# A change to a kernel

A Trainium2 kernel in raw Bass. Each change is traced through the code before it is run; then its result is given, and at the end why.

## The inputs

From the reference program:

~~~python
D_MODEL = 1024
BATCH = 1
SEQ = 256
DEPTH = 2
GRID_W = 64
CTX_LEN = 256
HEAD_DIM = 64
ATTN_WIDTH = D_MODEL // 2
N_Q_HEADS = ATTN_WIDTH // HEAD_DIM
N_KV_HEADS = N_Q_HEADS // 4
GQA_GROUP = N_Q_HEADS // N_KV_HEADS
KV_WIDTH = N_KV_HEADS * HEAD_DIM
POOL_WINDOWS = (2, 4, 8, 16)
N_POOL_GROUPS = len(POOL_WINDOWS)
POOL_WIDTH = D_MODEL // 4
POOL_GROUP = POOL_WIDTH // N_POOL_GROUPS
N_FOURIER_GROUPS = 4
FOURIER_WIDTH = D_MODEL // 4
FOURIER_GROUP = FOURIER_WIDTH // N_FOURIER_GROUPS
MIX_WIDTH = ATTN_WIDTH + POOL_WIDTH + FOURIER_WIDTH
Q_END = ATTN_WIDTH
K_END = Q_END + KV_WIDTH
KV_END = K_END + KV_WIDTH
POOL_END = KV_END + POOL_WIDTH
IN_WIDTH = POOL_END + FOURIER_WIDTH
D_FF = -(-8 * D_MODEL // (3 * 256)) * 256
Q_BLOCK = 128
ROPE_THETA = 10000.0
EPS = 1e-6
DEPTH_2 = 1
D_MIX = D_MODEL
D_ATT = D_MIX // 2
ATT_HEAD_DIM = 64
ATT_HEADS = D_ATT // ATT_HEAD_DIM
D_MLSTM = D_MIX - D_ATT
MLSTM_HEADS = 4
MLSTM_HEAD_DIM = D_MLSTM // MLSTM_HEADS
def setup_inputs(seed=0):
    out = dict(first_inputs(seed))
    for name, value in second_inputs(seed + 1).items():
        if name != "x":
            out[name + "_2"] = value
    return out
def setup_inputs(seed=0):
    import zlib
    import numpy as np
    out = dict(_drawn_inputs(seed))
    spreads = {}
    factors = {'b_ada': 2.732,
     'g_mix': 4.772,
     'g_ffn': 2.847,
     'q_gain': 8.0,
     'k_gain': 8.0,
     'pool_scale': 6.508,
     'b_ada_2': 3.596,
     'norm1_g_2': 8.0,
     'conv_b_2': 64.0,
     'attn_out_g_2': 8.0,
     'mlstm_out_g_2': 8.0,
     'norm2_g_2': 8.0,
     'b_rg_2': 8.0,
     'b_re_2': 34.337,
     'norm_f_g_2': 8.755}
    for name, (base, spread) in spreads.items():
        noise = np.random.default_rng([zlib.crc32(name.encode()), seed]).standard_normal(out[name].shape)
        drawn = base * np.exp(spread * noise) if base else spread * noise
        out[name] = jnp.asarray(drawn.astype(out[name].dtype))
    for name, factor in factors.items():
        out[name] = (out[name] * factor).astype(out[name].dtype)
    return out
~~~

## The kernel

This version passes the check below. Parts that the changes do not touch are left out, as marked.

~~~python
import numpy as np
import concourse.bass as bass
from concourse import mybir
F32 = mybir.dt.float32
F32R = mybir.dt.float32r
BF16 = mybir.dt.bfloat16
I32 = mybir.dt.int32
U32 = mybir.dt.uint32
ALU = mybir.AluOpType
ACT = mybir.ActivationFunctionType
AX = mybir.AxisListType
D = 1024
KT = 8
NEG = -1.0e30
EPS = 1e-6
HALF = 11
# ... lines 17 to 23 left out
V_N1, V_N2, V_NF, V_CW, V_CB, V_AG, V_MG = 56, 64, 72, 80, 112, 120, 124
# ... lines 25 to 27 left out
S_ID, S_BD, S_COS, S_SIN = 0, 128, 256, 512
S_END = 768
B_R2, B_TRI, B_TRIT, B_SLT, B_IOTA, B_FREQ, B_MOD, B_PICK, B_PMOD = 0, 128, 384, 512, 640, 896, 897, 1025, 1281
B_END = 1282
def constants():
# ... lines 33 to 78 left out
    res[:, S_COS:S_SIN] = np.cos(ang)
    res[:, S_SIN:S_END] = np.sin(ang)
# ... lines 81 to 86 stand in the diff
    two[:, B_IOTA:B_FREQ] = np.arange(256)
    two[:, B_PMOD] = i % CAP
# ... lines 89 to 95 left out
KB = 1024
BASE = 16512
SLOTS = 8
# ... lines 99 to 101 left out
        self.slot, self.landed, self.fill, self.used, self.after = slot, landed, fill, None, None
class Ring:
    def __init__(self, n):
        self.n, self.i, self.held, self.counts, self.inside, self.loads = n, 0, set(), [0] * n, [None] * n, []
    def plan(self, fill, hold=False, parts=1):
        while self.i % self.n in self.held:
            self.i += 1
        k = self.i % self.n
        self.i += 1
        if hold:
            self.held.add(k)
        self.counts[k] += 16 * parts
        load = Load(k, self.counts[k], fill)
        load.after, self.inside[k] = self.inside[k], load
        self.loads.append(load)
        return load
class Tile:
    def __init__(self, parts, n, N, pair=None):
        self.parts, self.n, self.N, self.out, self.pair, self.bank, self.after = parts, n, N, None, pair, None, None
def fm(ap, k):
    return ap.rearrange("p (k n) -> p k n", k=k)
def block_program(nc, A):
    def sem(name):
        return nc.alloc_semaphore(name)
    def at(name, shape, dt, off):
        return nc.alloc_sbuf_tensor_at(name, shape, dt, offset=BASE + off)
    oX, oH, oG, oR, oZ, oS, oW = 0, 16 * KB, 48 * KB, 92 * KB, 156 * KB, 176 * KB, 176 * KB + 9888
    o2 = oG + 16 * KB
    XT = at("XT", [128, KT, 512], F32, oX)
    HH = at("HH", [128, KT, 512], F32R, oH)
    HL = at("HL", [128, KT, 512], F32R, oH + 16 * KB)
    GH = at("GH", [128, HALF, 512], F32R, oG)
    GL = at("GL", [128, HALF, 512], F32R, oG + 22 * KB)
    R = [at(f"R{i}", [128, 2048], F32, oR + 8 * KB * i) for i in range(SLOTS)]
    WH = [at(f"WH{i}", [128, HALF, 128], F32R, oW + i * 11264) for i in range(2)]
    WL = [at(f"WL{i}", [128, HALF, 128], F32R, oW + i * 11264 + 5632) for i in range(2)]
    QT = at("QT", [128, 4, 512], F32, oZ)
# ... lines 139 to 141 left out
    RES = at("RES", [128, S_END], F32, oS)
    ONES = at("ONES", [128, 128], F32, oS + 3072)
    VEC = at("VEC", [128, 304], F32, oS + 3584)
# ... lines 145 to 147 left out
    ST = at("ST", [128, 48], F32, oS + 8640)
    EB = at("EB", [128, 8], F32, oS + 8832)
# ... lines 150 to 152 left out
    ZT = [at(f"ZT{i}", [128, 512], F32, oG + 2 * KB * i) for i in range(3)]
    HSQ = [at(f"HSQ{q}", [128, 512], F32, oG + 6 * KB + 2 * KB * q) for q in range(5)]
    RSQ = at("RSQ", [128, 512], F32, oG + 22 * KB)
    RSK = at("RSK", [32, 512], F32, oG + 24 * KB)
# ... lines 157 to 163 left out
    M2H = at("M2H", [128, 8, 256], F32R, oG)
    M2L = at("M2L", [128, 8, 256], F32R, oG + 8 * KB)
    QKM = at("QKM", [128, 8, 259], F32, o2)
    QK2 = at("QK2", [128, 8, 256], F32, o2 + 8320)
# ... lines 168 to 174 stand in the diff
    POSI = at("POSI", [128, 256], I32, oZ + 11 * KB)
    QA = at("QA", [128, 4, 256], F32, oZ)
# ... lines 177 to 179 left out
    OM = at("OM", [128, 4, 256], F32, oZ + 16 * KB)
    ZU = [XT[:, 0, 256:512], at("ZU1", [128, 256], F32, oG + 2 * KB)[:, :]]
# ... lines 182 to 187 stand in the diff
    QW = at("QW", [128, 4, 128], F32, oZ + 8 * KB)
    KW = at("KW", [128, 4, 128], F32, oZ + 10 * KB)
    CN = at("CN", [128, 4, 129], F32, oG + 4 * KB)
    HN = at("HN", [128, 4, 2, 128], F32, oG + 12 * KB)
    DN = at("DN", [128, 4, 256], F32, o2)
    JK = XT[:, 0, 256:512]
    AO = [XT[:, 1 + p, 256:512] for p in range(4)]
# ... lines 195 to 209 left out
    SLOT = [at(f"SLOT{i}", [128, 2, 256], F32, oH + 16 * KB + 2 * KB * i) for i in range(2)]
    SB_T = [at(f"SBT{i}", [128, 256], F32, oH + 20 * KB + KB * i) for i in range(3)]
    U = [at(f"U{i}", [128, 256], F32, oH + 23 * KB + KB * i) for i in range(2)]
    SIL = at("SIL", [128, 4, 32], F32, oH + 25 * KB)
    HT = [at(f"HT{i}", [128, 4, 32], F32, oH + 26 * KB + 512 * i) for i in range(2)]
    Y = [at(f"Y{i}", [128, 256], F32, oH + 27 * KB + KB * i) for i in range(2)]
    ZERO = at("ZERO", [128, 512], BF16, oH + 30 * KB)
    SS = at("SS", [128, 2, 4], F32, oH + 29 * KB)
    RS = at("RS", [128, 2], F32, oH + 29 * KB + 64)
    JUNK = [at(f"JUNK{i}", [128, 256], F32, oH + 16 * KB + KB * i) for i in range(8)]
    OUT = at("OUT", [128, 2, 1024], F32, oR + 24 * KB)
    PS = [nc.alloc_psum_tensor(f"ps{i}", [128, 512], F32) for i in range(8)]
    ident = RES[:, S_ID:S_BD]
    bd = RES[:, S_BD:S_COS]
# ... lines 224 to 227 left out
    d_res, d_vec, d_wp, d_two, d_wr, d_out = (sem(n) for n in ("d_res", "d_vec", "d_wp", "d_two", "d_wr", "d_out"))
# ... lines 229 to 232 left out
    s_wh, s_wl, s_mm, s_xr = (sem(n) for n in ("s_wh", "s_wl", "s_mm", "s_xr"))
    s_evi, s_ztr, s_z = (sem(n) for n in ("s_evi", "s_ztr", "s_z"))
    s_hsq, s_hnm, s_hln, s_hex, s_hnd, s_rp, s_rope = (
        sem(n) for n in ("s_hsq", "s_hnm", "s_hln", "s_hex", "s_hnd", "s_rp", "s_rope"))
    s_sco, s_max, s_ex, s_rcp, s_nrm, s_tn, s_pt, s_pv = (
# ... lines 238 to 240 left out
    s_tab, s_cs, s_cv, s_cvs, s_gt, s_ao, s_m2h, s_m2l, s_mla, s_mld, s_mlp = (
        sem(n) for n in ("s_tab", "s_cs", "s_cv", "s_cvs", "s_gt", "s_ao", "s_m2h", "s_m2l", "s_mla", "s_mld", "s_mlp"))
    s_rtp, s_rta, s_rtd, s_zero, s_close, s_g2, s_rs, d_nf = (
        sem(n) for n in ("s_rtp", "s_rta", "s_rtd", "s_zero", "s_close", "s_g2", "s_rs", "d_nf"))
    s_mc, s_mn, s_num, s_hq, s_hr, s_hf, s_mt = (sem(n) for n in ("s_mc", "s_mn", "s_num", "s_hq", "s_hr", "s_hf", "s_mt"))
    s_cvt, s_warm, s_wd = sem("s_cvt"), sem("s_warm"), sem("s_wd")
    s_kq, s_hbc, s_hpk = sem("s_kq"), sem("s_hbc"), sem("s_hpk")
    s_ints, s_join, s_fsq, s_fr, s_fo = (sem(n) for n in ("s_ints", "s_join", "s_fsq", "s_fr", "s_fo"))
    ring = Ring(SLOTS)
# ... lines 250 to 269 left out
        return ring.plan(fill, parts=3)
# ... lines 271 to 282 left out
    def plan_tiles(src, cols, N, fill=0, each=8):
# ... lines 284 to 297 left out
        load = ring.plan(fill, parts=2)
        for x in range(2):
            tiles.append(Tile([(load, 128 * x, 8)], 128, N, pair=x))
        load.used = (s_wl, len(tiles))
    tok = [token_load("x"), token_load("ctx")]
    for load in tok:
        load.used = (s_xt, 8)
    plan_ada(8)
    consts, first_of = [], {}
    for i in range(2):
        N = 512 if i == 0 else 256
# ... lines 309 to 322 left out
        for load in consts[i]:
# ... lines 324 to 330 left out
        ring.held = set()
        for half in range(2):
# ... lines 333 to 344 left out
            for c in range(4):
                pair = [(down_load(A["w_down"][i], HALF * half + k0, kn, 256 * c), kn) for k0, kn in ((0, 6), (6, 5))]
                for j in range(2):
                    tiles.append(Tile([(load, 128 * j, kn) for load, kn in pair], 128, N))
# ... lines 349 to 359 stand in the diff
        if name == "g":
# ... lines 361 to 367 left out
        load.used = (s_wl, len(tiles))
# ... lines 369 to 375 stand in the diff
        for j in range(10):
            tiles[first_of["in", i] + j].out = (s_evi, 10 * i + j + 1)
    XR = {("out", 0): 0, ("down", 0, 0): 16, ("down", 0, 1): 32, ("out", 1): 48, ("down", 1, 0): 56, ("down", 1, 1): 64,
          "out2": 72}
    for key, n0 in XR.items():
# ... lines 381 to 405 left out
        tile.after = last_in.get(tile.bank)
# ... lines 407 to 409 left out
    def bank_of(t):
        return PS[tiles[t].bank]
    def rows(ap, pattern, **kw):
        return ap.rearrange(pattern, **kw)
    one, two = "(a p) -> a p", "l (a p) -> (l a) p"
# ... lines 415 to 428 left out
        for dst, src in vector_rows[odd::2]:
# ... lines 430 to 474 left out
        load, k = ada[a], a % 8
# ... lines 476 to 490 left out
        elif b in (5, 8):
# ... lines 492 to 504 left out
        which, c = b // 3, 16 * (b % 3)
        col = (V_BADA + 48 * which if which < 2 else V_BADA2) + c
        mod = MOD[:, which, c:c + 16, :].rearrange("p (g j) r -> p g j r", g=4)
        bias = VEC[:, col:col + 16].rearrange("p (g j) -> p g j", g=4).unsqueeze(3).to_broadcast([128, 4, 4, 3])
# ... lines 509 to 533 left out
    def pe_sum(e, n, k, N):
        e.wait_ge(s_sqd if k % 2 else s_sqa, 4 * n + k // 2 + 1)
        e.matmul(PS[5][:, 0:N], ONES[:, :], TMP[k % 4][:, 0:N], start=(k == 0), stop=(k == KT - 1)).then_inc(s_sum, 1)
# ... lines 537 to 546 left out
    def act_norm(e, n, N, pooled, cols, shift, dst=None):
# ... lines 548 to 564 left out
    def dve_norm(e, n, N, scale, split=True, t0=None):
# ... lines 566 to 599 left out
    IN_ROOMS = more_rooms("WI", oG + 22 * KB, oG + 30 * KB)
    GU_ROOMS = more_rooms("WG", oG + 14 * KB, oG + 36 * KB)
# ... lines 602 to 621 stand in the diff
            n_dve += 1
# ... lines 623 to 626 left out
    def views(t, k0, load, col, K, room):
# ... lines 628 to 631 left out
        if tile.pair is None:
            ncol = load_cols(load, K)
            return fm(R[load.slot][:, 0:K * ncol], K)[:, :, col:col + tile.n], room[:, k0:k0 + K, 0:tile.n]
# ... lines 635 to 640 stand in the diff
        e.wait_ge(d_ring[load.slot], load.landed)
        w, H = views(t, 0, load, col, K, room[t][0])
        e.tensor_copy(H, w).then_inc(s_wd, 1)
    def act_split(e, t):
        if t == first_third:
            e.wait_ge(*third.after.used)
        if room[t][2]:
            e.wait_ge(s_mm, room[t][2])
        k0 = 0
        for load, col, K in tiles[t].parts:
# ... lines 651 to 658 left out
        for load, col, K in tiles[t].parts:
# ... lines 660 to 671 left out
    bank_free = {}
    def pe_tile(e, t, xh, xl, ready, mid=None):
        tile, b = tiles[t], bank_of(t)
        n, N = tile.n, tile.N
# ... lines 676 to 713 left out
    def pe_linear(e, t0, n, xh, xl, ready, after=None, mid=None):
        for j in range(n):
            if t0 not in fours:
                pe_tile(e, t0 + j, xh, xl, ready if j == 0 else None)
            elif j == 0:
                pe_four(e, t0, xh, xl, ready)
            elif j >= 4:
                pe_tile(e, t0 + j, xh, xl, None, None if mid is None else lambda: mid(j))
            if after is not None:
                after(j)
    def linear(split, e, t0, n, after=None, begun=0, then=None):
        for t in range(t0 + begun, t0 + 1):
            split(e, t)
        done = max(begun, 1)
        for j in range(n):
# ... lines 729 to 741 stand in the diff
        linear(act_split, e, t0, n, after, begun, then)
    def dve_linear(e, t0, n, after=None, begun=0, then=None):
# ... lines 744 to 748 left out
    def dve_residual(e, t, key, i, j, gate, streams):
        e.wait_ge(s_mm, t + 1)
        for s in range(streams):
            sl = slice(256 * s, 256 * s + 256)
# ... lines 753 to 755 left out
    def late(j, add):
        if j:
            add(j - 1)
        if j == KT - 1:
            add(j)
# ... lines 761 to 763 left out
    def act_in(e, i, j):
        t = first_of["in", i] + j
        N = tiles[t].N
        e.wait_ge(s_mm, t + 1)
        if j == 0:
            dst = KTr[:, 0:N]
        elif j in ROW_OF:
# ... lines 771 to 773 left out
            dst = ZT[z % 3][:, 0:N]
        else:
            dst = QT[:, j - 2, 0:N]
# ... lines 777 to 797 left out
        src, n = head_job(i, q)
# ... lines 799 to 809 left out
        root, sums = (RSQ[:, 0:n], PS[4][:, 0:n]) if queries else (RSK[:, :], PS[5][0:32, :])
        c = 4 * i + 2 * queries
        e.wait_ge(s_hnm, 2 * i + 1 + queries)
        e.activation(root, sums, ACT.Ln, bias=EB[0:128 if queries else 32, 0:1], scale=1.0 / 64).then_inc(s_kq, 1)
        e.wait_ge(s_kq, c + 1)
        e.activation(root, root, ACT.Exp, scale=-0.5).then_inc(s_kq, 1)
# ... lines 816 to 839 left out
        src, n = head_job(i, q)
# ... lines 841 to 855 left out
    def dve_rope(e, r, dst, straight, turned, cos, sin, a):
        e.tensor_tensor(a[:, 0:256], turned, sin, ALU.mult).then_inc(s_rope, 1)
        e.tensor_tensor(dst, straight, cos, ALU.mult).then_inc(s_rope, 1)
        e.wait_ge(s_rope, 3 * r + 2)
        e.tensor_tensor(dst, dst, a[:, 0:256], ALU.add).then_inc(s_rope, 1)
# ... lines 861 to 1012 left out
        A, s = steps[x - 2]
# ... lines 1014 to 1089 left out
    def dve_divide2(e, s):
# ... lines 1091 to 1095 left out
        for g in range(2):
            v = 48 + 2 * s + g
            e.wait_ge(s_rcp, v + 1)
# ... lines 1099 to 1106 stand in the diff
            for j in range(a + 1):
                last = e.transpose(PS[6][:, 256 * g + 128 * j:256 * g + 128 * j + 128], P2[v % 4][:, 128 * j:128 * j + 128], ident)
            last.then_inc(s_tn, 1)
    def act_turned2(e, s):
# ... lines 1111 to 1114 left out
        for g in range(2):
            e.activation(PT2[g][:, 0:a + 1, 128 * a:128 * a + 128], PS[6][:, 256 * g:256 * g + n].rearrange("p (j n) -> p j n", n=128),
# ... lines 1117 to 1123 stand in the diff
            for j in range(n):
                for g in range(2):
# ... lines 1126 to 1130 left out
    def act_out2(e, m):
        e.wait_ge(s_pv, 24 + 2 * m + 2)
        e.activation(AO[m], PS[7][:, 0:256], ACT.Copy).then_inc(s_ao, 1)
    def pool_squares_a(e):
        for m in range(4):
            e.wait_ge(s_ao, m + 1)
            e.tensor_tensor(SQ[m // 2][:, 256 * (m % 2):256 * (m % 2) + 256], AO[m], AO[m], ALU.mult).then_inc(s_hsq, 1)
    def pe_sums_a(e):
# ... lines 1139 to 1158 stand in the diff
            e.wait_ge(s_gl, o - 2)
        if scale is None:
            e.tensor_copy(t[:, 0:256], bank[:, 0:256]).then_inc(s_ot, 1)
        else:
            e.tensor_scalar(t[:, 0:256], bank[:, 0:256], scale, None, ALU.mult).then_inc(s_ot, 1)
# ... lines 1164 to 1166 left out
    def dve_out(e, o, bank, m, lo, scale=None):
# ... lines 1168 to 1192 left out
        for o, (S, x) in enumerate(MIX[i]):
# ... lines 1194 to 1223 left out
        for o, (S, x) in enumerate(MIX[i]):
# ... lines 1225 to 1235 left out
        for o, (S, x) in enumerate(MIX[i]):
# ... lines 1237 to 1247 left out
        N, g = tiles[t].N, 11 * (2 * i + half) + m
# ... lines 1249 to 1261 left out
        N, g = tiles[t].N, 11 * (2 * i + half) + m
# ... lines 1263 to 1286 left out
        N = 512 if i == 0 else 256
# ... lines 1288 to 1291 left out
        def sums(n, key):
            def after(j):
                fills = GAP.get(n, ()) if j == KT - 1 else ()
                for a in fills[0:2]:
                    pe_fill(e, a)
                late(j, lambda k: pe_sum(e, n, k, N))
                for a in fills[2:]:
                    pe_fill(e, a)
            return after
# ... lines 1301 to 1310 left out
        N, ns = (512, 2) if i == 0 else (256, 1)
        t0 = first_of["in", i]
# ... lines 1313 to 1322 left out
        def sums(n, key):
            def add(k):
                if k % 2 == 0:
                    x_done(e, key, k, ns)
                act_square(e, n, k, N)
            return add
# ... lines 1329 to 1344 left out
    def dve_layer(e, i):
        N, ns = (512, 2) if i == 0 else (256, 1)
        t0 = first_of["in", i]
# ... lines 1348 to 1354 left out
        def residual(key, gate, n=None):
# ... lines 1356 to 1359 left out
            def after(j):
# ... lines 1361 to 1384 left out
    def pool_second(e):
# ... lines 1386 to 1400 stand in the diff
        e.wait_ge(s_tab, 2)
# ... lines 1402 to 1408 left out
        for q, (c, src) in enumerate(((c1, ang), (c2, rr), (c3, rr))):
# ... lines 1410 to 1427 left out
    def act_copy2(e, j):
# ... lines 1429 to 1431 left out
        e.wait_ge(s_mm, t + 1)
        src = bank_of(t)[:, 0:256]
        if name == "qa":
            e.activation(QA[:, m, :], src, ACT.Copy, scale=0.125).then_inc(s_evi, 1)
        elif name == "ka":
            e.activation(KA[:, m, :], src, ACT.Copy).then_inc(s_evi, 1)
# ... lines 1438 to 1445 stand in the diff
            n, c = conv_of[j]
            e.activation(QKM[:, c, 3:259], src, ACT.Copy).then_inc(s_cv, 1)
            e.activation(QK2[:, c, :], src, ACT.Identity, bias=VEC[:, V_CB + c:V_CB + c + 1],
                         scale=VEC[:, V_CW + 24 + c:V_CW + 24 + c + 1]).then_inc(s_cv, 1)
# ... lines 1450 to 1459 left out
    def act_silu2(e, h):
        e.wait_ge(s_cvt, 6 * h + 6)
        for c in (h, 4 + h):
            e.activation(QK2[:, c, :], QK2[:, c, :], ACT.Silu).then_inc(s_cvs, 1)
# ... lines 1464 to 1476 stand in the diff
        e.wait_ge(s_ztr, 10 + q + 1)
# ... lines 1478 to 1496 stand in the diff
        e.wait_ge(s_cs, 2)
# ... lines 1498 to 1504 stand in the diff
            pe_gate_columns(e)
# ... lines 1506 to 1510 left out
        if 0 <= j - 11 < 8:
# ... lines 1512 to 1523 stand in the diff
            pe_state(e, STAGE2.index(j))
        if j in STAGE3:
            pe_heads(e, STAGE3.index(j))
    def act_in2_end(e, j):
# ... lines 1528 to 1530 left out
        if 0 <= j - 11 < 8:
# ... lines 1532 to 1545 stand in the diff
            act_silu2(e, 0)
# ... lines 1547 to 1558 stand in the diff
    def dve_in2_end(e, j):
        if j == 5:
# ... lines 1561 to 1602 stand in the diff
        e.wait_ge(*done)
        e.activation(M2H[:, m, :], src, ACT.Copy).then_inc(s_m2h, 1)
    def dve_mixed2(e, m, src):
        e.wait_ge(s_m2h, m + 1)
        e.tensor_tensor(M2L[:, m, :], src, M2H[:, m, :].bitcast(F32), ALU.subtract).then_inc(s_m2l, 1)
    ab, cum, mm_ = (XT[0:4, 5 + j, 256:512] for j in range(3))
    lf, bb, em, nm, wi = ab, GI[:, :], GF[:, :], ab, cum
    def act_gates(e):
        e.wait_ge(s_gt, 2)
        e.activation(ab, GF[:, :], ACT.Abs).then_inc(s_mla, 1)
        e.wait_ge(s_mla, 1)
        e.activation(ab, ab, ACT.Exp, scale=-1.0).then_inc(s_mla, 1)
        e.wait_ge(s_mla, 2)
        e.activation(ab, ab, ACT.Ln, bias=ONES[0:4, 0:1]).then_inc(s_mla, 1)
    def act_gate_exps(e):
        e.wait_ge(s_mld, 9)
# ... lines 1619 to 1629 stand in the diff
    def act_head_squares(e, h):
        e.wait_ge(s_num, 5 * h + 5)
        if h:
            e.wait_ge(s_hq, 2 * h)
# ... lines 1634 to 1644 stand in the diff
        e.wait_ge(s_mla, 3)
        e.scalar_tensor_tensor(lf, GF[:, :], 0.0, ab, ALU.min, ALU.subtract).then_inc(s_mld, 1)
        e.wait_ge(s_mld, 1)
        for c in range(2):
            sl = slice(128 * c, 128 * c + 128)
            e.tensor_tensor_scan(cum[:, sl], ones4, lf[:, sl], 0.0, ALU.mult, ALU.add).then_inc(s_mld, 1)
    def dve_gate_scan(e):
        e.wait_ge(s_mld, 3)
        e.tensor_tensor(bb, GI[:, :], cum, ALU.subtract).then_inc(s_mld, 1)
        e.wait_ge(s_mld, 4)
        e.tensor_tensor_scan(mm_[:, 0:128], bb[:, 0:128], bb[:, 0:128], 0.0, ALU.max, ALU.max).then_inc(s_mld, 1)
        e.wait_ge(s_mld, 5)
        e.tensor_tensor(S1[:, :], cum[:, 127:128], mm_[:, 127:128], ALU.add).then_inc(s_mld, 1)
    def dve_gate_rest(e):
        e.wait_ge(s_mld, 6)
        e.tensor_tensor_scan(mm_[:, 128:256], bb[:, 128:256], bb[:, 128:256], S1[:, 0:1], ALU.max, ALU.max).then_inc(s_mld, 1)
        e.wait_ge(s_mld, 7)
        e.tensor_scalar(nm, mm_, -1.0, None, ALU.mult).then_inc(s_mld, 1)
        e.tensor_tensor(em, cum, mm_, ALU.add).then_inc(s_mld, 1)
    def dve_gate_columns(e):
# ... lines 1665 to 1679 stand in the diff
    def dve_heads(e, h):
        d, bound = ST[:, 2 * h:2 * h + 2], BC[:, 8:16].rearrange("p (c h) -> p c h", c=2)[:, :, h]
        e.wait_ge(s_mn, h + 1)
        e.tensor_tensor(d, PS[5][:, 256:258], bound, ALU.max).then_inc(s_num, 1)
        e.wait_ge(s_num, 5 * h + 1)
        e.scalar_tensor_tensor(d, PS[5][:, 256:258], -1.0, d, ALU.mult, ALU.max).then_inc(s_num, 1)
        e.wait_ge(s_num, 5 * h + 2)
        e.reciprocal(d, d).then_inc(s_num, 1)
        e.wait_ge(s_num, 5 * h + 3)
        for c in range(2):
# ... lines 1690 to 1707 stand in the diff
        last.then_inc(s_mlp, 1)
    def pe_decay(e):
        e.wait_ge(s_mld, 8)
# ... lines 1711 to 1721 left out
    def pe_weighted(e, h):
        e.wait_ge(*((s_mld, 12 + 3 * h) if h else (s_ao, 4)))
        e.wait_ge(s_cvs, 2 * h + 2)
        for c in range(2):
            sl = slice(128 * c, 128 * c + 128)
            last = e.matmul(PS[7][:, sl], QK2[:, 4 + h, sl], QK2[:, h, sl], start=True, stop=True)
        last.then_inc(s_mlp, 1)
# ... lines 1729 to 1743 stand in the diff
            if c:
                e.matmul(PS[5][:, sl], QW[:, h, :], CN[:, h, 0:128], start=False, stop=True)
        for c in range(2):
            sl = slice(128 * c, 128 * c + 128)
# ... lines 1748 to 1751 left out
    def pe_head_turn(e, h):
        e.wait_ge(s_hf, 2 * h + 2)
        for c in range(2):
            last = e.transpose(PS[TURN_BANK[h]][:, 128 * c:128 * c + 128], HN[:, h, c, :], ident)
        last.then_inc(s_mt, 1)
    def mixed2(k):
        return (s_m2l, k + 1)
# ... lines 1759 to 1780 stand in the diff
            if k % 2 == 0:
                x_done(e, "out2", k, 1)
# ... lines 1783 to 1786 left out
    def dve_second(e):
        dve_norm(e, 4, 256, one_scale(4, 8, V_N1), t0=first_of["in2"])
# ... lines 1789 to 1803 stand in the diff
        def add(k):
# ... lines 1805 to 1807 left out
        def after(j):
# ... lines 1809 to 1811 left out
        dve_norm(e, 5, 256, one_scale(5, 32, V_N2), split=False)
# ... lines 1813 to 1840 left out
    LOADS = 6
    def expert_view(b, j):
        src = w_src[(0, 1, 0, 1, 2, 2)[j]]
# ... lines 1844 to 1848 left out
        src, kn = expert_view(b, j)
        load = ring.plan(lambda e, k: e.dma_start(fm(R[k][:, :], kn), src).then_inc(d_ring[k], 16))
        load.used = (X0.used, LOADS * b + j + 1)
# ... lines 1852 to 2055 left out
        S, g = SLOT[B % 2], X.base // BATCH + B
# ... lines 2057 to 2083 left out
        slot, count, value = X.rooms[LOADS * b + j]
# ... lines 2085 to 2352 left out
~~~

## The check

Each version is built for the chip and then run in the instruction-level simulator with its race detector on. The run must end, and the outputs must be finite and agree with the reference within bounds. A version can fail by a data race, a semaphore race, a deadlock, NaN or inf, wrong values, a read of memory that it has not written, or a refusal by the build. The simulator fills memory that was never written with NaN and refuses most reads of bytes that still belong to an earlier tile.

## Change 1, to the kernel above

~~~diff
--- before.py
+++ after.py
@@ -81,6 +81,7 @@
     two = np.zeros((128, B_END))
     i = np.arange(128)
     two[:, B_R2:B_TRI] = r2.T
+    two[:, B_TRI:B_TRI + 128] = i[:, None] % 32 == 16 * (i[None, :] // 64)
     two[:, B_TRI + 128:B_TRIT] = np.where(i[None, :] <= i[:, None], 0, NEG)
     two[:, B_TRIT:B_SLT] = np.where(i[:, None] <= i[None, :], 0, NEG)
     two[:, B_SLT:B_IOTA] = i[:, None] < i[None, :]
@@ -168,7 +169,6 @@
     TWO = at("TWO", [128, B_END], F32, o2 + 16512)
     GI = at("GI", [4, 256], F32, o2 + 23712)
     GF = at("GF", [4, 256], F32, o2 + 24736)
-    BG = at("BG", [4, 2], F32, o2 + 25760)
     SEL = at("SEL", [4, 4, 128], F32, o2 + 25792)
     BC = at("BC", [128, 16], F32, o2 + 27840)
     S1 = at("S1", [4, 1], F32, o2 + 27904)
@@ -182,6 +182,7 @@
     RT2 = [at(f"RTA{j}", [128, 256], F32, oG + KB * j) for j in range(2)]
     P2 = [at(f"PB{j}", [128, 256], F32, oG + (4 + j) * KB) for j in range(4)]
     PT2 = [at(f"PTB{j}", [128, 2, 256], F32, oG + (8 + 2 * j) * KB) for j in range(2)]
+    RSA = at("RSA", [128, 256], F32, oG + 7 * KB)
     SQ = [at(f"SQ{j}", [128, 512], F32, oG + (12 + 2 * j) * KB) for j in range(2)]
     WT = at("WT", [128, 4, 256], F32, oZ)
     SWt = at("SWt", [128, 4, 256], F32, oZ + 4 * KB)
@@ -349,11 +350,9 @@
                     for load, _ in pair:
                         load.used = (s_wl, len(tiles))
     first_of["in2"] = len(tiles)
-    pieces = [("qa", m) for m in range(4)] + [("ka", m) for m in range(4)] + [("va", m) for m in range(4)] + [("g", 0)]
-    for h in range(4):
-        pieces += [(n, h) for n in ("q", "v", "k")]
-    pieces += [("o", h) for h in range(4)]
-    third = ring.plan(None, hold=True, parts=0)
+    pieces = [("qa", m) for m in range(4)] + [("g", 0)] + [(n, m) for n in ("ka", "va", "v") for m in range(4)]
+    pieces += [(n, h) for h in range(4) for n in ("q", "k")] + [("o", h) for h in range(4)]
+    third, fourth = (ring.plan(None, hold=True, parts=0) for _ in range(2))
     column_of = {"qa": 0, "ka": 512, "va": 1024, "q": 1536, "k": 2048, "v": 2560, "o": 3072}
     halves = {}
     for j, (name, m) in enumerate(pieces):
@@ -369,7 +368,8 @@
     N_IN2 = len(pieces)
     first_of["out2"] = len(tiles)
     plan_tiles(A["w_out_2"][0], [128 * m for m in range(8)], 256)
-    third.used = (s_mm, first_of["out2"] + 3)
+    third.used = (s_mm, first_of["out2"])
+    fourth.used = (s_mm, first_of["out2"] + 3)
     ring.held = set()
     N_TILES = len(tiles)
     for i in range(2):
@@ -602,20 +602,25 @@
     IN2_ROOMS = more_rooms("WJ", oG + 8 * KB, oG + 16 * KB)
     fours = {first_of["in", 0]: IN_ROOMS, first_of["in", 1]: IN_ROOMS, first_of["gu", 0, 0]: GU_ROOMS,
              first_of["gu", 1, 0]: GU_ROOMS, first_of["in2"]: IN2_ROOMS}
-    W3 = (at("W3H", [128, 8, 128], F32R, oR + 8 * KB * third.slot), at("W3L", [128, 8, 128], F32R, oR + 8 * KB * third.slot + 4 * KB))
-    fours[first_of["out2"]] = [None, (at("WOH", [128, 8, 128], F32R, oH), at("WOL", [128, 8, 128], F32R, oH + 4 * KB))]
-    in_turn = [(WH[0], WL[0]), (WH[1], WL[1]), W3]
+    def held(tag, load):
+        return [at(f"{tag}{x}", [128, 8, 128], F32R, oR + 8 * KB * load.slot + 4 * KB * y) for y, x in enumerate("HL")]
+    OUT2_ROOMS = [held("WQ", fourth)] + [[at(f"WO{j}{x}", [128, 8, 128], F32R, oH + 8 * KB * j + 4 * KB * y)
+                                          for y, x in enumerate("HL")] for j in range(4)]
+    in_turn = [(WH[0], WL[0]), (WH[1], WL[1]), held("WP", third)]
     room, x, users = {}, 0, [0, 0, 0]
-    first_third = first_of["in2"] + 4
+    first_third, t2 = first_of["in2"] + 5, first_of["out2"]
+    fours[t2] = OUT2_ROOMS
     for t in range(N_TILES):
         t0 = t - 2 if t - 2 in fours else t - 3 if t - 3 in fours else None
-        if t0 is not None and fours[t0][t - t0 - 2] is not None:
+        if t2 + 2 <= t < t2 + 7:
+            room[t] = (*OUT2_ROOMS[t - t2 - 2], t2 if t > t2 + 2 else 0)
+        elif t0 is not None:
             room[t] = (*fours[t0][t - t0 - 2], t0)
-            continue
-        x = 2 if t == first_third else x % (3 if first_third < t < first_of["out2"] + 3 else 2)
-        room[t] = (*in_turn[x], users[x])
-        users[x] = t + 1
-        x += 1
+        else:
+            x = 2 if t == first_third else x % (3 if first_third < t < t2 else 2)
+            room[t] = (*in_turn[x], users[x])
+            users[x] = t + 1
+            x += 1
     high, n_act, n_dve = {}, 0, 0
     for t in range(N_TILES):
         if t - 2 in fours or t - 3 in fours:
@@ -635,6 +640,8 @@
         return (R[load.slot][:, :].rearrange("p (k h n) -> p k h n", k=8, h=2)[:, :, :, 64 * tile.pair:64 * tile.pair + 64],
                 room[:, 0:8, :].rearrange("p k (h n) -> p k h n", h=2))
     def dve_high(e, t):
+        if t == t2 + 2:
+            e.wait_ge(*fourth.after.used)
         if room[t][2]:
             e.wait_ge(s_mm, room[t][2])
         load, col, K = tiles[t].parts[0]
@@ -729,13 +736,15 @@
             ahead = j + 1 if t0 not in fours else j + 4 if j < 2 else j + 1
             if t0 == first_of["in2"]:
                 ahead = j + 4 if j < 3 else j + 2
+            elif t0 == t2:
+                ahead = j + 4
             while done < min(ahead + 1, n):
                 split(e, t0 + done)
                 done += 1
             if j == n - 1 and then is not None:
                 split(e, then)
             if j >= n - 2 and t0 == first_of["in2"]:
-                split(e, first_of["out2"] + j - n + 2)
+                split(e, t2 + j - n + 2)
             if after is not None:
                 after(j)
     def act_linear(e, t0, n, after=None, begun=0, then=None):
@@ -1099,8 +1108,7 @@
             e.tensor_scalar(P2[v % 4][:, 0:n], P2[v % 4][:, 0:n], stats(v)[:, 2:3], None, ALU.mult).then_inc(s_nrm, 1)
     def pe_turn2(e, s):
         a = s % 2
-        if s:
-            e.wait_ge(s_pt, 48 + 2 * s)
+        e.wait_ge(*((s_pt, 48 + 2 * s) if s else (s_rope, 54)))
         for g in range(2):
             v = 48 + 2 * s + g
             e.wait_ge(s_nrm, v + 1)
@@ -1117,7 +1125,7 @@
                          ACT.Copy).then_inc(s_pt, 1)
     def pe_values2(e, m):
         e.wait_ge(s_pt, 48 + 4 * m + 4)
-        e.wait_ge(s_z, 14)
+        e.wait_ge(s_z, 10 + m + 1)
         if m:
             e.wait_ge(s_ao, m)
         for lo, hi, n in ((0, 128, 1), (128, 256, 2)):
@@ -1139,20 +1147,21 @@
         e.wait_ge(s_mld, 12)
         for m in range(4):
             e.wait_ge(s_hsq, 10 + m + 1)
-            c = slice(256 * (m % 2), 256 * (m % 2) + 256)
-            e.matmul(PS[4 + m // 2][:, c], bd, SQ[m // 2][:, c], start=True, stop=True).then_inc(s_hnm, 1)
-    def act_roots_a(e):
-        for x in range(2):
-            e.wait_ge(s_hnm, 4 + 2 * x + 2)
-            e.activation(SQ[x][:, :], PS[4 + x][:, :], ACT.Ln, bias=EB[:, 0:1], scale=1.0 / 64).then_inc(s_hln, 1)
-        for x in range(2):
-            e.wait_ge(s_hln, x + 1)
-            e.activation(SQ[x][:, :], SQ[x][:, :], ACT.Exp, scale=-0.5).then_inc(s_hex, 1)
+            last = e.matmul(PS[4][32 * m:32 * m + 32, 0:256], bd[:, 0:128:4], SQ[m // 2][:, 256 * (m % 2):256 * (m % 2) + 256],
+                            start=True, stop=True)
+        last.then_inc(s_hnm, 1)
+    SPREAD_BANK = (4, 7, 6, 5)
+    def pe_spread_a(e):
+        e.wait_ge(s_hex, 1)
+        e.wait_ge(s_mld, 24)
+        e.wait_ge(s_num, 15)
+        for m in range(4):
+            r = slice(32 * m, 32 * m + 32)
+            e.matmul(PS[SPREAD_BANK[m]][:, 0:256], TWO[r, B_TRI:B_TRI + 128], RSA[r, :], start=True, stop=True).then_inc(s_hbc, 1)
     def dve_norms_a(e):
         for m in range(4):
-            e.wait_ge(s_hex, m // 2 + 1)
-            e.scalar_tensor_tensor(AO[m], AO[m], VEC[:, V_AG + m:V_AG + m + 1], SQ[m // 2][:, 256 * (m % 2):256 * (m % 2) + 256],
-                                   ALU.mult, ALU.mult).then_inc(s_hnd, 1)
+            e.wait_ge(s_hbc, 7 + m)
+            e.scalar_tensor_tensor(AO[m], AO[m], VEC[:, V_AG + m:V_AG + m + 1], PS[SPREAD_BANK[m]][:, 0:256], ALU.mult, ALU.mult)                .then_inc(s_hnd, 1)
     def dve_out_copy(e, o, bank, scale=None):
         t = MU[o % 3]
         if o >= 3:
@@ -1386,15 +1395,15 @@
         e.wait_ge(s_mx, 30)
         e.dma_start(POSI[:, :], A["positions_2"][0].partition_broadcast(128)).then_inc(d_two, 16)
         e.dma_start(EB[:, 2:4], A["k_two"][:, B_FREQ:B_FREQ + 2]).then_inc(d_two, 16)
+        for j in range(2):
+            e.dma_start(EB[0:4, 4 + j:5 + j], A["b_gate_2"][0][4 * j:4 * j + 4].rearrange("(h o) -> h o", o=1)).then_inc(d_two, 16)
         e.wait_ge(s_mm, first_of["in2"])
         e.dma_start(TWO[:, :], A["k_two"]).then_inc(d_two, 16)
-        for j in range(2):
-            e.dma_start(BG[:, j:j + 1], A["b_gate_2"][0][4 * j:4 * j + 4].rearrange("(h o) -> h o", o=1)).then_inc(d_two, 16)
     LIM = 3.1415925
     ang, nn, rr, rc, mk = (TMP[j][:, 256:512] for j in range(5))
     cos2, sin2 = cos1, sin1
     def dve_angles(e):
-        e.wait_ge(d_two, 32)
+        e.wait_ge(d_two, 64)
         e.tensor_copy(ang, POSI[:, :]).then_inc(s_tab, 1)
         e.wait_ge(s_tab, 1)
         e.tensor_scalar(ang, ang, EB[:, 2:3], None, ALU.mult).then_inc(s_tab, 1)
@@ -1438,8 +1447,8 @@
         elif name in ("va", "v"):
             q = ROWS2[j]
             if q >= 2:
-                e.wait_ge(s_ztr, 10 + (q - 1 if q < 4 else q))
-            e.activation(ZU[q % 2 if q < 4 else 0], src, ACT.Copy).then_inc(s_evi, 1)
+                e.wait_ge(s_ztr, 10 + q - 1)
+            e.activation(ZU[q % 2], src, ACT.Copy).then_inc(s_evi, 1)
         elif name == "o":
             e.activation(OM[:, m, :], src, ACT.Copy).then_inc(s_evi, 1)
         else:
@@ -1464,13 +1473,9 @@
     def pe_rows2(e, j):
         q = ROWS2[j]
         e.wait_ge(*tiles[first_of["in2"] + j].out)
-        e.wait_ge(*((s_z, 10 + q) if q else (s_rope, 54)))
-        if q == 5:
-            e.wait_ge(s_mld, 10)
-        elif q == 7:
-            e.wait_ge(s_mla, 14)
+        e.wait_ge(*((s_z, 10 + q) if q else (s_rope, 48)))
         for a in range(2):
-            last = e.transpose(PS[3][:, 128 * a:128 * a + 128], ZU[q % 2 if q < 4 else 0][:, 128 * a:128 * a + 128], ident)
+            last = e.transpose(PS[3][:, 128 * a:128 * a + 128], ZU[q % 2][:, 128 * a:128 * a + 128], ident)
         last.then_inc(s_ztr, 1)
     def dve_rows2(e, j):
         q = ROWS2[j]
@@ -1478,19 +1483,19 @@
         e.tensor_copy((VA if q < 4 else VM)[:, :, 128 * (q % 4):128 * (q % 4) + 128],
                       PS[3][:, 0:256].rearrange("p (a n) -> p a n", n=128)).then_inc(s_z, 1)
     def dve_gates(e):
-        t = first_of["in2"] + 12
+        t = first_of["in2"] + 4
         e.wait_ge(s_mm, t + 1)
         for x, dst in enumerate((GI, GF)):
-            e.tensor_scalar(dst[:, :], bank_of(t)[32 * x:32 * x + 4, 0:256], BG[:, x:x + 1], None, ALU.add).then_inc(s_gt, 1)
+            e.tensor_scalar(dst[:, :], bank_of(t)[32 * x:32 * x + 4, 0:256], EB[0:4, 4 + x:5 + x], None, ALU.add).then_inc(s_gt, 1)
     def pe_rotary2(e, m):
         e.wait_ge(s_evi, 20 + 4 + m + 1)
         e.wait_ge(d_two, 80)
-        if m:
-            e.wait_ge(s_rope, 30 + 6 * m)
+        if m >= 2:
+            e.wait_ge(s_rope, 30 + 6 * (m - 1))
         else:
             e.wait_ge(*tiles[first_of["in2"] + 3].out)
         for x, src in enumerate((QA, KA)):
-            last = e.matmul(PS[3][:, 256 * x:256 * x + 256], TWO[:, B_R2:B_R2 + 128], src[:, m, :], start=True, stop=True)
+            last = e.matmul(PS[3 + 3 * (m % 2)][:, 256 * x:256 * x + 256], TWO[:, B_R2:B_R2 + 128], src[:, m, :], start=True, stop=True)
         last.then_inc(s_rp, 1)
     def dve_rotary2(e, m):
         e.wait_ge(s_rp, 6 + m + 1)
@@ -1498,7 +1503,8 @@
         for x, src in enumerate((QA, KA)):
             if m:
                 e.wait_ge(s_rope, 30 + 3 * (2 * m + x - 1))
-            dve_rope(e, 10 + 2 * m + x, src[:, m, :], src[:, m, :], PS[3][:, 256 * x:256 * x + 256], cos2, sin2, RT2[x])
+            dve_rope(e, 10 + 2 * m + x, src[:, m, :], src[:, m, :], PS[3 + 3 * (m % 2)][:, 256 * x:256 * x + 256], cos2, sin2,
+                     RT2[x])
     STAGE1, STAGE2, STAGE3 = (22, 23, 24, 26), (23, 24, 25, 27), (24, 25, 26, 28)
     def pe_in2_end(e, j):
         if j == 18:
@@ -1512,12 +1518,14 @@
             pe_turn2(e, j - 11)
         if j in (13, 15, 17, 19):
             pe_values2(e, (j - 13) // 2)
-        if 5 <= j < 9:
-            pe_rotary2(e, j - 5)
+        if 6 <= j < 10:
+            pe_rotary2(e, j - 6)
         if j - 1 in ROWS2:
             pe_rows2(e, j - 1)
-        if j == 21:
+        if j == 22:
             pe_sums_a(e)
+        elif j == 27:
+            pe_spread_a(e)
         if j in STAGE1:
             pe_weighted(e, STAGE1.index(j))
         if j in STAGE2:
@@ -1532,14 +1540,12 @@
             act_turned2(e, j - 11)
         if j in (14, 16, 18, 20):
             act_out2(e, (j - 14) // 2)
-        if j == 13:
+        if j == 5:
             act_gates(e)
-        elif j == 17:
+        elif j == 9:
             act_gate_exps(e)
         elif j == 19:
             act_decay(e)
-        elif j == 22:
-            act_roots_a(e)
         if j in STAGE2:
             act_state(e, STAGE2.index(j))
         if j == 21:
@@ -1547,12 +1553,12 @@
             act_silu2(e, 1)
         elif j == 23:
             act_silu2(e, 2)
+        elif j == 25:
+            act_silu2(e, 3)
+            act_head_squares(e, 0)
         elif j == 26:
-            act_silu2(e, 3)
-        if j in (25, 26, 27):
-            act_head_squares(e, j - 25)
-        if j == 27:
-            act_head_roots(e, 0, 3)
+            act_head_squares(e, 1)
+            act_roots(e)
         elif j == 28:
             e.wait_ge(s_evi, 40)
             e.activation(OM[:, :, :], OM[:, :, :], ACT.Sigmoid).then_inc(s_mla, 1)
@@ -1561,42 +1567,42 @@
             e.memset(QKM[:, :, 0:3], 0.0).then_inc(s_tab, 1)
             for h in range(4):
                 e.tensor_scalar(SEL[:, h, :], ONES[0:4, :], ident[0:4, h:h + 1], None, ALU.mult).then_inc(s_tab, 1)
-        if 6 <= j < 10:
-            dve_rotary2(e, j - 6)
+        if 7 <= j < 11:
+            dve_rotary2(e, j - 7)
         if j == 18:
             dve_gate_columns(e)
         if j - 1 in ROWS2:
             dve_rows2(e, j - 1)
         if j in conv_of:
             dve_taps(e, j)
-        elif j == 12:
+        elif j == 4:
             dve_gates(e)
         if 0 <= j - 9 < 8:
             dve_max2(e, j - 9)
         if 0 <= j - 10 < 8:
             dve_divide2(e, j - 10)
-        if j == 14:
+        if j == 6:
             dve_gate_sums(e)
-        elif j == 15:
+        elif j == 7:
             dve_gate_scan(e)
-        elif j == 16:
+        elif j == 8:
             dve_gate_rest(e)
         elif j == 18:
             dve_decay(e)
-        elif j == 24:
+        elif j == 27:
+            dve_high(e, t2 + 2)
             dve_norms_a(e)
-        elif j == 25:
             for m in range(4):
                 e.wait_ge(s_hnd, 10 + m + 1)
                 e.tensor_copy(M2H[:, m, :], AO[m]).then_inc(s_m2h, 1)
-        elif j == 26:
             for m in range(4):
                 dve_mixed2(e, m, AO[m])
+        elif j == 28:
+            dve_high(e, t2 + 3)
+            dve_head_scale(e, 0)
+            dve_head_scale(e, 1)
         if j in STAGE1:
             dve_weighted(e, STAGE1.index(j))
-        if j == 28:
-            for h in range(3):
-                dve_head_scale(e, h)
         if j in STAGE3:
             dve_heads(e, STAGE3.index(j))
     def act_mixed2(e, m, src, done):
@@ -1619,11 +1625,9 @@
         e.activation(em, em, ACT.Exp, scale=-1.0).then_inc(s_mla, 1)
         e.activation(wi[:, 0:128], mm_[:, 128:256], ACT.Exp, bias=S1[:, 0:1], scale=-1.0).then_inc(s_mla, 1)
     def act_decay(e):
-        for h in range(4):
-            e.wait_ge(s_mld, 11 + h // 2)
-            for c in range(2):
-                sl = slice(128 * c, 128 * c + 128)
-                e.activation(WT[:, h, sl], WT[:, h, sl], ACT.Exp, bias=BC[:, 4 * c + h:4 * c + h + 1]).then_inc(s_mla, 1)
+        for x in range(2):
+            e.wait_ge(s_mld, 11 + x)
+            e.activation(WT[:, 2 * x:2 * x + 2, :], WT[:, 2 * x:2 * x + 2, :], ACT.Exp).then_inc(s_mla, 1)
     def act_state(e, h):
         e.wait_ge(s_mc, h + 1)
         e.activation(CN[:, h, :], PS[3][:, 256:385], ACT.Copy).then_inc(s_mla, 1)
@@ -1634,11 +1638,20 @@
         for c in range(2):
             e.activation(JK[:, 128 * c:128 * c + 128], HN[:, h, c, :], ACT.Square, accum_out=ST[:, 8 + 2 * h + c:9 + 2 * h + c])\
                 .then_inc(s_hq, 1)
-    def act_head_roots(e, h0, h1):
-        ss, n0 = ST[:, 8 + 2 * h0:8 + 2 * h1], 2 if h0 else 0
-        e.wait_ge(s_hq, 2 * h1)
+    def act_roots(e):
+        e.wait_ge(s_hnm, 5)
+        e.activation(RSA[:, :], PS[4][:, 0:256], ACT.Ln, bias=EB[:, 0:1], scale=1.0 / 64).then_inc(s_hln, 1)
+        act_head_log(e, 0)
+        e.wait_ge(s_hln, 1)
+        e.activation(RSA[:, :], RSA[:, :], ACT.Exp, scale=-0.5).then_inc(s_hex, 1)
+        act_head_exp(e, 0)
+    def act_head_log(e, h):
+        ss = ST[:, 8 + 2 * h:12 + 2 * h]
+        e.wait_ge(s_hq, 2 * h + 4)
         e.activation(ss, ss, ACT.Ln, bias=EB[:, 0:1], scale=1.0 / 128).then_inc(s_hr, 1)
-        e.wait_ge(s_hr, n0 + 1)
+    def act_head_exp(e, h):
+        ss = ST[:, 8 + 2 * h:12 + 2 * h]
+        e.wait_ge(s_hr, h + 1)
         e.activation(ss, ss, ACT.Exp, scale=-0.5).then_inc(s_hr, 1)
     def dve_gate_sums(e):
         ones4 = ONES[0:4, 0:128]
@@ -1665,15 +1678,19 @@
         e.wait_ge(s_mlp, 1)
         e.tensor_copy(BC[:, :], PS[3][:, 0:16]).then_inc(s_mld, 1)
     def dve_decay(e):
+        e.wait_ge(s_mld, 10)
         for x in range(2):
             e.wait_ge(s_mlp, 2 + x)
-            e.tensor_tensor(WT[:, 2 * x:2 * x + 2, :].rearrange("p h (c n) -> p (h c) n", c=2),
-                            PS[4 + x][:, :].rearrange("p (b n) -> p b n", n=128),
-                            TWO[:, B_TRIT:B_TRIT + 128].unsqueeze(1).to_broadcast([128, 4, 128]), ALU.add).then_inc(s_mld, 1)
+            for h in (2 * x, 2 * x + 1):
+                for c in range(2):
+                    sl, p = slice(128 * c, 128 * c + 128), 256 * (h % 2) + 128 * c
+                    last = e.scalar_tensor_tensor(WT[:, h, sl], PS[4 + x][:, p:p + 128], BC[:, 4 * c + h:4 * c + h + 1],
+                                                  TWO[:, B_TRIT:B_TRIT + 128], ALU.add, ALU.add)
+            last.then_inc(s_mld, 1)
     K_SCALE = float(128 ** -0.5)
     def dve_weighted(e, h):
         e.wait_ge(s_mlp, 6 + 2 * h)
-        e.wait_ge(s_mla, 7 + 2 * h)
+        e.wait_ge(s_mla, 6 + h // 2)
         e.tensor_tensor(QW[:, h, :], QK2[:, h, 128:256], PS[6][:, 128 * h:128 * h + 128], ALU.mult).then_inc(s_mld, 1)
         e.tensor_scalar(KW[:, h, :], PS[7][:, 256:384], WT[:, h, 127:128], K_SCALE, ALU.mult, ALU.mult).then_inc(s_mld, 1)
         e.scalar_tensor_tensor(SWt[:, h, :], PS[7][:, 0:256], K_SCALE, WT[:, h, :], ALU.mult, ALU.mult).then_inc(s_mld, 1)
@@ -1690,18 +1707,18 @@
             e.tensor_scalar(HN[:, h, c, :], PS[5][:, 128 * c:128 * c + 128], ST[:, 2 * h + c:2 * h + c + 1], None, ALU.mult)\
                 .then_inc(s_num, 1)
     def dve_head_scale(e, h):
-        e.wait_ge(s_hr, 2 if h < 3 else 4)
+        e.wait_ge(s_hr, 2 + 2 * (h // 2))
         for c in range(2):
             e.tensor_scalar(HN[:, h, c, :], HN[:, h, c, :], ST[:, 8 + 2 * h + c:9 + 2 * h + c], None, ALU.mult).then_inc(s_hf, 1)
-    TURN_BANK = (4, 6, 7, 5)
+    TURN_BANK = (6, 4, 7, 5)
     def dve_gated(e, h):
         e.wait_ge(s_mt, h + 1)
-        e.wait_ge(s_mla, 18)
+        e.wait_ge(s_mla, 12)
         e.scalar_tensor_tensor(DN[:, h, :], PS[TURN_BANK[h]][:, 0:256], VEC[:, V_MG + h:V_MG + h + 1], OM[:, h, :], ALU.mult,
                                ALU.mult).then_inc(s_mld, 1)
     def pe_gate_columns(e):
         e.wait_ge(s_mla, 5)
-        e.wait_ge(s_z, 15)
+        e.wait_ge(s_z, 18)
         for x, src in enumerate((bb, em)):
             for c in range(2):
                 last = e.transpose(PS[3][:, 8 * x + 4 * c:8 * x + 4 * c + 4], src[:, 128 * c:128 * c + 128], ident[0:4, 0:4])
@@ -1729,15 +1746,17 @@
         e.transpose(PS[7][:, 256:384], QK2[:, 4 + h, 0:128], ident).then_inc(s_mlp, 1)
     def pe_state(e, h):
         e.wait_ge(s_mld, 14 + 3 * h)
-        e.wait_ge(s_z, 17 if h == 0 else 18)
         if h:
-            e.wait_ge(s_mla, 13 + h)
+            e.wait_ge(s_mla, 7 + h)
         e.matmul(PS[3][:, 256:384], KW[:, h, :], VM[:, 0, 128 * h:128 * h + 128], start=True, stop=True)
         e.matmul(PS[3][:, 384:385], KW[:, h, :], ONES[:, 0:1], start=True, stop=True).then_inc(s_mc, 1)
     def pe_heads(e, h):
         e.wait_ge(s_mld, 15 + 3 * h)
-        e.wait_ge(s_mla, 14 + h)
-        e.wait_ge(*((s_num, 5 * h) if h else (s_hln, 2)))
+        e.wait_ge(s_mla, 8 + h)
+        if h:
+            e.wait_ge(s_num, 5 * h)
+        if h == 3:
+            e.wait_ge(s_hnd, 14)
         for c in range(2):
             sl = slice(128 * c, 128 * c + 128)
             e.matmul(PS[5][:, sl], SWt[:, h, sl], VM[:, c, 128 * h:128 * h + 128], start=True, stop=(c == 0))
@@ -1759,22 +1778,24 @@
     def pe_second(e):
         pe_linear(e, first_of["in2"], N_IN2, hh, hl, waiting(e, normed(4)), lambda j: pe_in2_end(e, j))
         def ready(k):
-            if k == 1:
-                for h in range(3):
-                    pe_head_turn(e, h)
-            elif k == 5:
-                pe_head_turn(e, 3)
+            for h in {1: (0, 1), 5: (2, 3)}.get(k, ()):
+                pe_head_turn(e, h)
             e.wait_ge(*mixed2(k))
-        bank_free[first_of["out2"] + 3] = (s_mla, 17)
-        pe_linear(e, first_of["out2"], 8, lambda k, N: M2H[:, k, :], lambda k, N: M2L[:, k, :], ready,
-                  lambda j: late(j, lambda k: pe_sum(e, 5, k, 256)))
+        def sums(j):
+            if j >= 4:
+                pe_sum(e, 5, 2 * j - 8, 256)
+                pe_sum(e, 5, 2 * j - 7, 256)
+        bank_free[t2 + 3] = (s_mla, 11)
+        pe_linear(e, t2, 8, lambda k, N: M2H[:, k, :], lambda k, N: M2L[:, k, :], ready, sums)
     def act_second(e):
         act_split(e, first_of["in2"] + 1)
         act_rstd(e, 4, 256, 4)
         act_norm(e, 4, 256, False, 256, lambda k: MOD[:, 2, k, V2:V2 + 1])
         act_linear(e, first_of["in2"], N_IN2, lambda j: act_in2_end(e, j), begun=4)
+        act_head_squares(e, 2)
         act_head_squares(e, 3)
-        act_head_roots(e, 3, 4)
+        act_head_log(e, 2)
+        act_head_exp(e, 2)
         for h in range(4):
             act_mixed2(e, 4 + h, DN[:, h, :], (s_mld, 25 + h))
         def add(k):
@@ -1789,15 +1810,15 @@
         for t in range(first_of["in2"] + 1, first_of["in2"] + 4):
             dve_split(e, t)
         dve_linear(e, first_of["in2"], N_IN2, lambda j: dve_in2_end(e, j), begun=4)
-        t2 = first_of["out2"]
-        dve_high(e, t2 + 2)
-        dve_high(e, t2 + 3)
-        for h in range(3):
-            dve_gated(e, h)
+        dve_gated(e, 0)
+        dve_gated(e, 1)
+        dve_mixed2(e, 4, DN[:, 0, :])
+        dve_mixed2(e, 5, DN[:, 1, :])
+        dve_head_scale(e, 2)
         dve_head_scale(e, 3)
-        for h in range(3):
-            dve_mixed2(e, 4 + h, DN[:, h, :])
+        dve_gated(e, 2)
         dve_gated(e, 3)
+        dve_mixed2(e, 6, DN[:, 2, :])
         dve_mixed2(e, 7, DN[:, 3, :])
         dve_split(e, t2 + 2)
         dve_split(e, t2 + 3)
~~~

### Trace

1. The diff, hunk by hunk.
- Constants: columns 128:256 of `two` get a 0/1 selector.
- `BG` is dropped. `RSA` is added at oG+7 KB, 1 KB per partition.
- `pieces`: gate tile moves to 4, ka 5..8, va 9..12, v 13..16, q/k 17..24, o 25..28. A second ring slot, `fourth`, is held.
- Rooms: `WQ` in the fourth slot, `WO0..3` over oH..oH+32 KB, `WP` in the third slot, cycled until t2.
- `dve_high`, `linear`: new wait and new lookahead.
- `pe_turn2`, `pe_values2`, `pe_rows2`, rotary: waits and banks 3 and 6.
- Attention norm: banks 4, 7, 6, 5 and `s_hnm`, `s_hex`, `s_hbc`, `s_hnd`.
- Gate bias in `EB` columns 4 and 5, with new `d_two` counts.
- Decay, head roots, `TURN_BANK`, `s_mla` counts and the out2 order.

2. Piece count. 4+1+12+8+4 = 29, and the old list was 12+1+12+4 = 29. The evicted qa, ka, va, v and o tiles number 20, so `s_evi` goes from 20 to 40, which the sigmoid awaits. `pe_rotary2(m)` waits 24+m+1, which is ka m at tile 5+m. PE does that at j=6+m, one trip later. The order holds.

3. Bias DMA. The increments are POSI 16, EB 32, two biases 64 and TWO 80. `dve_angles` waits 64, so all four small transfers have their full count; rotary waits 80. The Trainium skill warns that a partial sum of in-flight DMAs is unsafe. Can TWO fill the 64? TWO is issued after `s_mm` reaches `first_of["in2"]`. Its ordering against the earlier arrivals depends on where `dve_angles` is called, and that line is not printed. The old wait of 32 had the same exposure to more DMAs, so the new form narrows it without proving it. Other uses of `EB` columns 4 and 5 are also not printed.

4. Rotary banks. m=0 uses bank 3, m=1 bank 6, m=2 bank 3, m=3 bank 6. Before m=2, PE waits `s_rope` 36, the end of m=0 (30+6). Before m=3 it waits 42. `pe_rows2` q=0 waits 48, the end of m=2, the last bank 3 user. `pe_turn2` s=0 writes bank 6 and waits 54, the end of m=3. Both banks are covered.

5. V rows. `ZU[q % 2]`: the write of q waits `s_ztr` 10+q-1, the transpose of q-2. For q=4 that is 13; for q=7 it is 16. Transposes wait `s_z` 10+q before reusing bank 3. `pe_values2(m)` waits 10+m+1, exactly its VA columns. `pe_gate_columns` waits 18, all eight rows, so the removed `s_z`, `s_mld` and `s_mla` waits are no longer needed. VM is written from j=14 on; its address is not printed.

6. Gates. DVE writes GI and GF at j=4, ACT runs at 5, DVE at 6, 7, 8, ACT exps at 9. `s_mld` is 3, 6, 9 and `s_mla` 3 then 5. GI lies at oG+40096, inside old GL, whose readers precede in2. `ab`, `cum` and `mm_` are XT rows 5..7, separate from AO rows 1..4 and ZU0 row 0. No cycle appears.

7. Decay. `s_mld` 10 protects BC. The formula adds PS, BC and the mask, then takes exp; that equals the old exp with bias. Offset p = 256*(h%2)+128c matches the old four blocks. Only the last of four DVE instructions increments; the Trainium skill gives VectorE a strict FIFO queue and a pipeline drain per op, and the four outputs are disjoint. `s_mla` becomes 6, 7 (decay), 8..11 (states), 12 (sigmoid). `dve_weighted` waits 6+h//2, `pe_state` 7+h, `pe_heads` 8+h, `dve_gated` 12 and `bank_free` 11. All agree.

8. Attention sums. `bd[:, 0:128:4]` has 32 columns: 16 in each 64-head block. Output partitions 32m..32m+15 hold head 0's sum and the next 16 head 1's. All 128 partitions are written, each quadrant by its own `start=True`; zero regions are per bank and quadrant, so none clears another. `s_hnm` was 4 and becomes 5, as `act_roots` waits.

9. Spread. The selector row i is 1 where i%32 is 0 for columns below 64, or 16 above. It picks the right row of RSA. The four row tiles write four different banks, which respects the skill's rule on row tiles. Bank 4 is freed by `s_hex` 1, banks 6 and 7 by `s_mld` 24 (12 plus 12), bank 5 by `s_num` 15. `pe_heads(3)` then waits `s_hnd` 14. `dve_norms_a` has one PSUM tensor, which is legal. Its wait of 7+m presumes `s_hbc` is 6 after the layers; those increments are not printed.

10. Do the selector columns have another reader? Columns 128:256 stood at zero in front of the causal mask at 256:384. A `dve_max2` adding a 256-wide mask for the second query block would now add ones to some scores. Its lines are not printed. The printed lines show no such reader, so this stays open.

11. Memory overlaps. RSA shares P2[3], whose last read is `pe_turn2(7)` at j=18; RSA is written at 26. M2H 7 comes after the spread. HN overlays SQ, yet `dve_heads(0)` waits on PE work issued after `pe_sums_a`. CN overlays M2H 4 and 5, written only after the gated heads. M2L 4 and 5 overlay HN 0 and 1, both already turned.

12. Late schedule. `act_head_squares(0)` at 25 and (1) at 26 follow `dve_heads` at 24 and 25. Root counts: log 0 gives 1, exp 2, log 2 gives 3, exp 4; `dve_head_scale` waits 2 or 4. Silu 3 at 25 needs taps of tile 24. Spread at PE 27 needs ACT 26 and DVE 26; DVE 27 needs spread; PE 28 needs DVE 27. Turns 0, 1 need `s_hf` 4 from j=28, turns 2, 3 need 8, issued before any wait on those turns. No deadlock.

13. Rooms. The last in2 tile takes room 2; t2 takes room 1 (user tile 27), t2+1 room 0 (user tile 26). `WP` ends with in2, so `third.used` = t2 suits. `WQ` holds t2+2 and frees at t2+3. `WO` rooms overwrite HH and HL and wait `s_mm` t2. t2+7 takes room 1 after t2. `WO3` ends at oH+32 KB = oG. `ZERO` at oH+30 KB lies inside `WO3L`; its memset is not printed, so a conflict during out2 is neither shown nor excluded.

14. Weighing. Every printed count, bank and overlay agrees. The open items include the mask reader, `ZERO`'s time, the `s_hbc` base and the spare `EB` columns. The riskiest new access is the spread into banks 5, 6 and 7, closed by `e.wait_ge(s_mld, 24)` and `e.wait_ge(s_num, 15)`. The forecast is a pass, with wrong values from the mask columns next.

Verdict before the run: it passes the check (chance of passing: 64 in 100).

### Result

The version failed with a data race.

~~~text
RaceCondition: Single-core race (core 0)
WRITE(WO3L_209) without proper synchronization with prior op WRITE(ZERO_176) which is Pool instruction #60, but this WRITE is only synchronized with Pool instructions through #55.
Prior Instruction I-15979 :  PL Memset out=[dt.bfloat16@ZERO_176_set:[[512, 128], [1, 512]]] mode=Const constant=0  update:S[s_zero]++1
Current Instruction I-2144 : DVE TensorTensor wait:S[s_wh]>=180 out=[dt.float32r@WO3L_209_set:[[1024, 128], [1, 1024]]] in=[dt.float32@R0_54_set:[[2048, 128], [256, 8], [1, 128]], dt.float32@WO3H_208_set:[[1024, 128], [1, 1024]]] op=AluOpType.subtract  update:S[s_wl]++1
~~~

## Trying a fix

The current DVE subtract writes `WO3L`, the low half of tile t2+6, after `s_wh` 180; that reaches only Pool #55, while the prior memset of `ZERO` is Pool #60. The change's `for j in range(4)` puts `WO3L` at oH+28..32 KB, over `ZERO` at 30..31 KB, the overlap step 13 left open. A wait on `s_zero` could order the memset, but the split would still destroy zeros that later readers likely need. The repair here keeps that kilobyte out of the rooms. Recounted, in2's last tile takes room 1, t2 room 0, t2+1 room 1. Room 0 is idle after t2, so t2+6 can take it with the wait `s_mm` t2+1, and t2+7 takes room 1 with t2+2. No other room reaches `ZERO`.

~~~diff
--- before.py
+++ after.py
@@ -606,5 +606,5 @@
         return [at(f"{tag}{x}", [128, 8, 128], F32R, oR + 8 * KB * load.slot + 4 * KB * y) for y, x in enumerate("HL")]
     OUT2_ROOMS = [held("WQ", fourth)] + [[at(f"WO{j}{x}", [128, 8, 128], F32R, oH + 8 * KB * j + 4 * KB * y)
-                                          for y, x in enumerate("HL")] for j in range(4)]
+                                          for y, x in enumerate("HL")] for j in range(3)]
     in_turn = [(WH[0], WL[0]), (WH[1], WL[1]), held("WP", third)]
     room, x, users = {}, 0, [0, 0, 0]
@@ -613,5 +613,5 @@
     for t in range(N_TILES):
         t0 = t - 2 if t - 2 in fours else t - 3 if t - 3 in fours else None
-        if t2 + 2 <= t < t2 + 7:
+        if t2 + 2 <= t < t2 + 6:
             room[t] = (*OUT2_ROOMS[t - t2 - 2], t2 if t > t2 + 2 else 0)
         elif t0 is not None:
~~~

The `WO` rooms now end at oH+24 KB, so no weight split touches `ZERO`. Tiles t2+6 and t2+7 wait for t2 and t2+1, which PE finishes in the first group of four without needing either, so no cycle arises. No space or semaphore count is added. What remains is what the race may have hidden: a left-out reader of the new selector columns, or later users of oH+16..24 KB under `WO2`. A pass is more likely than not. Chance of passing: 74 in 100.

The patched version passed the check.

The run confirms that taking `ZERO` out from under the rooms cures the fault and that no second one was hidden; the patched version was not run on a chip. It gives up the fourth `WO` room, `WO3`: t2+6 now waits `s_mm` t2+1 instead of t2, and t2+7 waits t2+2. Another place to mend is the address of `ZERO`. That its zeros are read later remains a guess at left-out lines, and neither hunk was tested alone.

## Why change 1 failed

The rule, from the message, is that two writes to one place need ordering. The only printed reuse guard of the room, `s_mm`, counts PE work and not Pool work. Before the change, the address protected `ZERO`: `WOH` and `WOL` ended at oH+8 KB.

The Trainium skill calls unsynced concurrent access a real hazard. On a chip (not run) a late memset could zero low weight parts, or the subtract could spoil `ZERO`.

The trace in hindsight. Step 13 found the place, then left it as "neither shown nor excluded", and step 14 still wrote that every overlay agrees. The memset's own lines are left out, but its window could be narrowed. `ZERO` lies in `HL`, which in2 likely still reads, so a usable memset falls after in2, the same point after which `WO3L` may be written. No printed line of the new room waits on `s_zero`. That made a race the leading forecast.

Step 13 also miscounted rooms. Index 5 takes room 2, then index i takes (i-6)%3, so index 28 has room 1 and index 26 room 2. In the failing version t2 therefore takes room 0 after index 27, t2+1 room 1 after index 28, and t2+7 room 0 after t2. Those waits still hold. Step 11's overlay list is slightly short: `CN` is 2064 bytes per partition from oG+4 KB, so it also covers the first 16 bytes of M2H 6, which is likewise written only after the gated heads. The doubts over the mask columns, the `s_hbc` base and the `EB` columns led to no failure: those lines are unchanged in the patched version, which passes.

To carry over. When a change lays new rooms over a dead buffer, list every other tensor placed in that range, and require that a wait or an explicit drain, or a chain of them, orders the new writes with each one's reads and writes. A wait on the matmul count orders a write after a Pool memset only if the matmuls it counts were themselves ordered after that memset.
